# A change to a kernel

A Trainium2 kernel in Tile for eight cores. Each change is traced through the code before it is run; then its result is given, and at the end why.

## The inputs

From the reference program:

~~~python
D_MODEL = 1024
BATCH = 1
SEQ = 1024
DEPTH = 1
GRID_W = 64
CTX_LEN = 256
S5_WIDTH = D_MODEL // 2
S5_GROUP = 16
S5_GROUPS = S5_WIDTH // S5_GROUP
S5_STATE = 64
CONV_WIDTH = D_MODEL - S5_WIDTH
CONV_K = 31
MIX_WIDTH = S5_WIDTH + CONV_WIDTH
IN_COLS = S5_WIDTH + 2 * CONV_WIDTH
D_FF = 4 * D_MODEL
EPS_RMS = 1e-6
EPS_LN = 1e-5
DT_MIN = 1e-3
DT_MAX = 1e-1
kernel_name = "hybrid_s5_conformer_prefix_dit_block"
_drawn_inputs = setup_float32
def setup_float32(seed: int = 0) -> dict:
    key = jax.random.key(0)
    ks = jax.random.split(key, 26)
    f32 = jnp.float32
    G, P, H = S5_GROUPS, S5_STATE, S5_GROUP
    def nrm(k, shape, scale):
        return jax.random.normal(k, shape, f32) * scale
    return {
        'x': nrm(ks[0], (BATCH, SEQ, D_MODEL), 1.0),
        'c': nrm(ks[1], (BATCH, D_MODEL), 1.0),
        'ctx': nrm(ks[2], (BATCH, CTX_LEN, D_MODEL), 1.0),
        'c_ctx': nrm(ks[3], (D_MODEL,), 1.0),
        'ada_w': nrm(ks[4], (DEPTH, D_MODEL, 6 * D_MODEL), 0.5 * D_MODEL ** -0.5),
        'ada_b': nrm(ks[5], (DEPTH, 6 * D_MODEL), 0.01),
        'norm1_g': 1.0 + nrm(ks[6], (DEPTH, D_MODEL), 0.02),
        'w_in': nrm(ks[7], (DEPTH, D_MODEL, IN_COLS), D_MODEL ** -0.5),
        's5_lam_re': -0.5 + nrm(ks[8], (DEPTH, 2, G, P), 0.01),
        's5_lam_im': jnp.pi * jnp.arange(P, dtype=f32) + nrm(ks[9], (DEPTH, 2, G, P), 0.01),
        's5_log_dt': jax.random.uniform(ks[10], (DEPTH, 2, G), f32, math.log(DT_MIN), math.log(DT_MAX)),
        's5_b_re': nrm(ks[11], (DEPTH, 2, G, P, H), (2 * H) ** -0.5),
        's5_b_im': nrm(ks[12], (DEPTH, 2, G, P, H), (2 * H) ** -0.5),
        's5_c_re': nrm(ks[13], (DEPTH, 2, G, H, P), P ** -0.5),
        's5_c_im': nrm(ks[14], (DEPTH, 2, G, H, P), P ** -0.5),
        's5_d': nrm(ks[15], (DEPTH, G, H), 1.0),
        's5_w_glu': nrm(ks[16], (DEPTH, S5_WIDTH, S5_WIDTH), S5_WIDTH ** -0.5),
        'conv_w': nrm(ks[17], (DEPTH, CONV_K, CONV_WIDTH), CONV_K ** -0.5),
        'conv_b': nrm(ks[18], (DEPTH, CONV_WIDTH), 0.01),
        'conv_ln_g': 1.0 + nrm(ks[19], (DEPTH, CONV_WIDTH), 0.02),
        'conv_ln_b': nrm(ks[20], (DEPTH, CONV_WIDTH), 0.01),
        'w_out': nrm(ks[21], (DEPTH, MIX_WIDTH, D_MODEL), MIX_WIDTH ** -0.5),
        'norm2_g': 1.0 + nrm(ks[22], (DEPTH, D_MODEL), 0.02),
        'mlp_w1': nrm(ks[23], (DEPTH, D_MODEL, D_FF), D_MODEL ** -0.5),
        'mlp_w2': nrm(ks[24], (DEPTH, D_FF, D_MODEL), D_FF ** -0.5),
        'final_g': 1.0 + nrm(ks[25], (D_MODEL,), 0.02),
    }
def setup_float32(seed=0):
    import zlib
    import numpy as np
    out = dict(_drawn_inputs(seed))
    spreads = {}
    factors = {'ctx': 64.0,
     'c_ctx': 64.0,
     'ada_b': 3.626,
     'norm1_g': 8.0,
     's5_lam_re': 64.0,
     's5_lam_im': 34.824,
     's5_log_dt': 41.904,
     's5_b_re': 48.48,
     's5_b_im': 49.656,
     's5_c_re': 49.048,
     's5_c_im': 49.4,
     'conv_b': 30.375,
     'conv_ln_g': 30.072,
     'conv_ln_b': 58.818,
     'norm2_g': 5.96,
     'final_g': 7.992}
    for name, (base, spread) in spreads.items():
        noise = np.random.default_rng([zlib.crc32(name.encode()), seed]).standard_normal(out[name].shape)
        drawn = base * np.exp(spread * noise) if base else spread * noise
        out[name] = __import__('jax').numpy.asarray(drawn.astype(out[name].dtype))
    for name, factor in factors.items():
        out[name] = (out[name] * factor).astype(out[name].dtype)
    return out
def setup_inputs():
    return {k: jnp.asarray(v).astype(jnp.bfloat16) for k, v in setup_float32(0).items()}
~~~

## The kernel

This version passes the check below. Parts that the changes do not touch are left out, as marked.

~~~python
import math
import numpy as np
import concourse.bass as bass
from concourse import mybir
from concourse.masks import make_identity
from concourse.libnrt import PhysicalAddress, get_dma_mask_from_physical, logical_to_physical_core_id
AF = mybir.ActivationFunctionType
ALU = mybir.AluOpType
AX = mybir.AxisListType
C8 = ("core_a", "core_b", "hbm")
GRP = [list(range(8))]
NK = 80
MAGIC = 12582912.0
SPI = 3.1415925
def input_shard_spec():
    return {
        "x": (None, C8, None),
        "ctx": (None, C8, None),
        "ada_w": (None, C8, None),
        "c": (None, C8),
        "c_ctx": (C8,),
# ... lines 22 to 34 left out
def kernel(tc, ins, outs):
    nc = tc.nc
    bf, f32 = mybir.dt.bfloat16, mybir.dt.float32
    V, S, P, T = nc.vector, nc.scalar, nc.gpsimd, nc.tensor
    ld = nc.sync.dma_start
    def coll(dst, src, pat, kind="rearrange", sizes=None):
        with tc.collective(replica_groups=GRP, shared_outs=[dst], sems=1) as cc:
            (recv,) = cc.sems
            inc = cc.remote_dma_broadcast_einops(dst, src, remote_sem=recv, sizes=sizes, **{kind: pat})
            cc.wait_inc(recv, inc, acquire=[dst])
# ... lines 45 to 48 left out
    def to_partner(dst, src):
        with tc.collective(replica_groups=GRP, shared_outs=[dst], sems=2) as cc:
            slot, passed = cc.sems
            hs = cc.remote_sem_update_broadcast(passed).ins
            for arm in tc.SwitchCoreId([mybir.EngineType.Pool], n=128):
                pa, mask = target(arm, (arm.logical % 8) ^ 1)
                cc.remote_dma(dst, src, remote_sem=slot, pid=pa.pnc, routing_id=pa.rid, dma_engine_mask=mask)
            cc.wait_inc(slot, 16, acquire=[dst])
            cc.wait_inc(passed, hs.remote_sem_inc(), acquire=[dst])
    def to_root(dst, src):
        with tc.collective(replica_groups=GRP, shared_outs=[dst], sems=2) as cc:
            slot, passed = cc.sems
            hs = cc.remote_sem_update_broadcast(passed).ins
            for arm in tc.SwitchCoreId([mybir.EngineType.Pool], n=512):
                rank = arm.logical % 8
                pa, mask = target(arm, 0)
                cc.remote_dma(dst[:, rank, :], src, remote_sem=slot, pid=pa.pnc, routing_id=pa.rid, dma_engine_mask=mask)
                if rank == 0:
                    base = arm.logical - rank
                    tot = 0
                    for r in range(8):
                        ph = logical_to_physical_core_id(base + r, arm.node_id_4 & 1, trn_type="TRN2")
                        tot += bin(get_dma_mask_from_physical(ph, arm.pa.phys)).count("1")
                    cc.wait_inc(slot, tot, acquire=[dst])
            cc.wait_inc(passed, hs.remote_sem_inc(), acquire=[dst])
    with tc.sbuf_pool(name="sb", bufs=1) as sb, tc.psum_pool(name="ps", bufs=1) as pp:
        pools = {"sb": (sb, None)}
        def opened(key, side):
            m = tc.sbuf_pool(name=key, bufs=1, side=side, reuse_waits="tile")
            pools[key] = (m.__enter__(), m)
        def closed(key):
            pools.pop(key)[1].__exit__(None, None, None)
        IN = {
            "A1": "wi ada xn cxn cx aT0 aT1 aTc md1g tc_",
            "A2": "e1 e2 e3 e4 aexr aexi ET dg Cr cwr",
            "S5": "SIN COS r8 Sp gg s1 s2 tkn tk W1 WS W2 MT U V2 Vc2 Vl Vc Vh Hc cvb Yc g1 g2 Yg zs zc hz Kb",
            "W1": "w1a w1b",
            "W2": "w2",
            "L": "u0 u1 ysend yrecv yown ob hn h2 h2p",
        }
        home = {n: key for key, names in IN.items() for n in names.split()}
        def t(name, shape, dt=bf):
            key = home.get(name, "sb")
            return pools[key][0].tile(shape, dt, name=name)
        opened("A1", "left")
        opened("S5", "right")
        opened("A2", "right")
        nb = [0]
        def bank(dt=f32, tag="s", bufs=5):
            nb[0] += 1
            return pp.tile([128, 512 if dt == f32 else 1024], dt, name=f"pb{nb[0]}", tag=tag, bufs=bufs)
        def after(inst, dep):
            tc.add_manual_dep(inst.ins, dep.ins.name, mybir.DependencyInfo(mybir.DependencyClass.Sync, mybir.DependencyReason.DATA), reason="queue order")
            return inst
        def bc(ap, shape, axis):
            return ap.unsqueeze(axis).to_broadcast(shape)
        flat = lambda a: a[:].rearrange("p a h -> p (a h)")
# ... lines 106 to 109 left out
        def tt(o, a, b, op, e=V):
            return e.tensor_tensor(out=o, in0=a, in1=b, op=op)
        K17 = [128, 8, 17]
        KN = [128, 8, NK]
        ms = tc.manual_schedule()
        ms.__enter__()
        xs = t("xs", [128, 1024])
        cc_ = t("cc_", [128, 2])
        lam = t("lam", [8, 256])
        rows = t("rows", [56, 128])
        rows2 = t("rows2", [17, 128])
        dtb = t("dtb", [128, 8])
        cx = t("cx", [32, 1024])
        ada = t("ada", [128, 6144])
        wi = t("wi", [128, 8, 1536])
        Bc = t("Bc", [128, 8, 16])
        Cr = t("Cr", [64, 2, 128])
        cwr = t("cwr", [31, 128])
        dT = t("dT", [16, 4])
        wg = t("wg", [128, 4, 512])
        wo = t("wo", [128, 8, 1024])
        fg = t("fg", [128, 1024])
        wiv = ins["w_in"][0].rearrange("(k p) c -> p k c", p=128)
        vec = lambda n: ins[n][0].rearrange("(q p) -> q p", p=128)
        ncd = nc.allow_non_contiguous_dma(reason="columns")
        ncd.__enter__()
# ... lines 136 to 144 stand in the diff
        ld(out=dtb[:], in_=ins["s5_log_dt"][:].flatten().rearrange("(o n) -> o n", o=1).to_broadcast([128, 8]))
        ld(out=cx[:], in_=ins["ctx"][0])
        ld(out=wi[:, 0:4, 0:512], in_=wiv[:, 0:4, 0:512])
        ld(out=rows[0:48, :], in_=vec("ada_b"))
# ... lines 149 to 164 stand in the diff
        make_identity(nc, idn[:])
        kk = t("kk", [128, NK], f32)
        P.iota(kk[:], pattern=[[1, NK]], base=0, channel_multiplier=0, allow_small_or_imprecise_dtypes=True)
        hpi = t("hpi", [128, 1], f32)
        V.memset(hpi[:], SPI / 2)
        sgn = t("sgn", [128, 1], f32)
        V.memset(sgn[0:64], 1.0)
        V.memset(sgn[64:128], -1.0)
# ... lines 173 to 176 left out
        ips = t("ips", [128, 256])
        V.tensor_copy(out=ips[:, 0:128], in_=idn[:])
        V.tensor_copy(out=ips[:, 128:192], in_=idn[:, 64:128])
        V.tensor_scalar(out=ips[:, 192:256], in0=idn[:, 0:64], scalar1=-1.0, scalar2=None, op0=ALU.mult)
        def warm(n, src=None):
            b_ = bank(tag="w", bufs=1)
            r = jw if src is None else src
            for _ in range(n):
                T.matmul(b_[:], lhsT=jw[:, 0:128], rhs=r[:], start=True, stop=True)
# ... lines 186 to 188 left out
        junk = t("junk", [128, 1024])
        st = t("st", [128, 16], f32)
        xn = t("xn", [128, 1024])
        cxn = t("cxn", [32, 1024])
        def rstd(dst, src, n, eps, parts=128):
            V.tensor_scalar(out=dst, in0=src, scalar1=1.0 / n, scalar2=eps, op0=ALU.mult, op1=ALU.add)
            P.tensor_tensor(out=dst, in0=dst, in1=mhalf[0:parts], op=ALU.pow)
        S.activation(out=th0[:], in_=cc_[:], func=AF.Tanh, scale=0.5)
        V.scalar_tensor_tensor(out=sc[:], in0=th0[:], scalar=1.0, in1=cc_[:], op0=ALU.add, op1=ALU.mult)
        V.tensor_scalar(out=scb[:], in0=sc[:], scalar1=0.5, scalar2=None, op0=ALU.mult)
        pm = bank()
# ... lines 200 to 251 stand in the diff
        V.tensor_copy(out=col[:], in_=pr[:, 0:56])
# ... lines 253 to 258 stand in the diff
        tt(den[:], den[:], d2[:], ALU.add)
        V.reciprocal(out=den[:], in_=den[:])
        warm(4)
        m1 = t("m1", [128, 16, 2], f32)
        V.tensor_reduce(out=m1[:].rearrange("p q a -> p (q a)"), in_=md1g[:].rearrange("p r a -> p a r"), op=ALU.add, axis=AX.X)
        tt(m1[:], m1[:], bc(col[:, 0:16], [128, 16, 2], 2), ALU.add)
        sc1 = t("sc1", [128, 8, 2], f32)
        V.scalar_tensor_tensor(out=sc1[:], in0=m1[:, 8:16, :], scalar=1.0, in1=bc(col[:, 48:56], [128, 8, 2], 2), op0=ALU.add, op1=ALU.mult)
        aT = [t(f"aT{i}", [128, 4, 128]) for i in range(2)]
        aTk = lambda k: aT[k // 4][:, k % 4, :]
        aTc = t("aTc", [128, 8, 32])
        for k in range(8):
            b_, o = where(k)
            src = b_[:, 128 * o:128 * o + 128]
            if k < 6:
# ... lines 274 to 279 stand in the diff
        tc_ = t("tc_", [128, 8, 32], f32)
        tt(tc_[:], pac[:, 0:256].rearrange("p (k n) -> p k n", k=8), sc1[:, :, 1:2].to_broadcast([128, 8, 32]), ALU.mult)
        tt(aTc[:], tc_[:], m1[:, 0:8, 1:2].to_broadcast([128, 8, 32]), ALU.add)
        are, aim = sm(K17), sm(K17)
        tt(are[:], mg[:], pcs[:], ALU.mult)
        tt(aim[:], mg[:], psn[:], ALU.mult)
# ... lines 286 to 310 stand in the diff
        tt(fim[:], a1i, lre, ALU.mult)
        tt(fre[:], nre[:], lre, ALU.mult)
        tt(u2[:], nre[:], lim, ALU.mult)
        tt(fre[:], fre[:], u1[:], ALU.add)
        tt(fim[:], fim[:], u2[:], ALU.subtract)
        tt(fre[:], fre[:], den[:], ALU.mult)
# ... lines 317 to 343 stand in the diff
        tt(q1[:], Bc[:], bc(fre[:], B3, 2), ALU.mult)
        tt(q2[:], Bsw[:], bc(fim[:], B3, 2), ALU.mult)
        tt(Bb[:, :, 0:16], q1[:], q2[:], ALU.add)
# ... lines 347 to 355 stand in the diff
        dg = t("dg", [128, 31, 128])
        e3, e4 = t("e3", X4), t("e4", X4)
        WS = t("WS", [128, 8, 2, 256])
        E4 = [128, 4, 16, 16]
        SIN = t("SIN", KN, f32)
        COS = t("COS", KN, f32)
        r8 = t("r8", KN, f32)
        def et(d):
            g4 = slice(4 * d, 4 * d + 4)
            tt(e1[:, g4, 0:16], aexr[:, g4, d:d + 16], bc(Bb[:, g4, 0:16], E4, 2), ALU.mult)
            tt(e2[:, g4, 0:16], aexi[:, g4, d:d + 16], bc(Bbs[:, g4], E4, 2), ALU.mult)
            tt(ET[:, g4], e1[:, g4, 0:16], e2[:, g4, 0:16], ALU.add)
        def ws(d, es):
            for gd in range(4 * d, 4 * d + 4):
                b_ = bank()
                for b in range(2):
                    T.matmul(b_[:, 256 * b:256 * b + 256], lhsT=ET[:, gd, 8 - 8 * b:16 - 8 * b].rearrange("p s h -> p (s h)"), rhs=ips[:], start=True, stop=True)
                dst = WS[:, gd].rearrange("p a b -> p (a b)")
                if es[gd % 4] == "S":
                    S.copy(out=dst, in_=b_[:])
                else:
                    V.tensor_copy(out=dst, in_=b_[:])
# ... lines 378 to 401 stand in the diff
        S.copy(out=U[:, :, 160:192], in_=puc[:, 0:128].rearrange("p (g c) -> p g c", g=4))
        hz = t("hz", [128, 8, 64])
        i_hz = V.scalar_tensor_tensor(out=hz[:].rearrange("p s f -> p (s f)"), in0=tg[:], scalar=1.0, in1=pv[:], op0=ALU.add, op1=ALU.mult)
        Vh = t("Vh", [128, 8, 64])
# ... lines 406 to 419 stand in the diff
        def smm(d):
            bs = bank(), bank()
            for w in range(2):
                for g in range(4):
                    for b in range(2):
                        rhs = U[:, g, b:160:2] if d == 0 else U[:, g, 190 + b:30 + b:-2]
                        T.matmul(bs[w][:, NK * g:NK * g + NK], lhsT=WS[:, 4 * d + g, b, 128 * w:128 * w + 128], rhs=rhs, start=(b == 0), stop=(b == 1))
            return bs
        def scan(d, bs):
            g4 = slice(4 * d, 4 * d + 4)
            fl = lambda a: a[:, g4].rearrange("p a c -> p (a c)")
            tt(fl(s1), bs[0][:, 0:4 * NK], fl(COS), ALU.mult)
            tt(fl(s2), bs[1][:, 0:4 * NK], fl(SIN), ALU.mult)
            tt(fl(Sp), fl(s1), fl(s2), ALU.add)
            V.tensor_tensor_scan(out=fl(gg), data0=fl(r8), data1=fl(Sp), initial=0.0, op0=ALU.mult, op1=ALU.add)
            cs = slice(15, 79) if d == 0 else slice(78, 14, -1)
# ... lines 436 to 446 stand in the diff
            o = pk[32 * g:32 * g + 32]
            tp = dict(tile_position=(0, 32 * g))
            l0, l1 = Bb[:, g, :], Bb[:, 4 + g, :]
            T.matmul(o[:, 256:496], lhsT=l0, rhs=W1[:, g, 1:16, :], start=True, stop=True, **tp)
            T.matmul(o[:, 0:240], lhsT=l1, rhs=W1[:, 4 + g, 1:16, :], start=True, stop=True, **tp)
            T.matmul(o[:, 240:256], lhsT=l0, rhs=W1[:, g, 0, :], start=True, stop=False, **tp)
            T.matmul(o[:, 240:256], lhsT=l1, rhs=W1[:, 4 + g, 16, :], start=False, stop=False, **tp)
            T.matmul(o[:, 240:256], lhsT=dD[:, g, :], rhs=idn[:, 0:16], start=False, stop=True, **tp)
        Kb = t("Kb", [128, 496])
# ... lines 456 to 492 stand in the diff
        Hc = t("Hc", [128, 4, 128])
        S.copy(out=Hc[:].rearrange("p a b -> p (a b)"), in_=phc[:, 0:512])
        W2 = t("W2", [128, 8, 256])
        def w2mm(q):
            b_ = bank()
            for i in range(2):
                gd = 2 * q + i
# ... lines 500 to 515 stand in the diff
            for i in range(2):
                g = 2 * q + i
                o = py[0:64, 256 * i:256 * i + 256]
                T.matmul(o, lhsT=g1[:, g, :], rhs=W1[:, g, 1:17, :], start=True, stop=False)
                T.matmul(o, lhsT=g2[:, g, :], rhs=W2[:, g, :], start=False, stop=False)
                T.matmul(o, lhsT=g1[:, 4 + g, :], rhs=W1[:, 4 + g, 0:16, :], start=False, stop=False)
                T.matmul(o, lhsT=g2[:, 4 + g, :], rhs=W2[:, 4 + g, :], start=False, stop=False)
                T.matmul(o, lhsT=U[:, g, 32:160:2], rhs=MT[:, g, 128:384], start=False, stop=False)
                T.matmul(o, lhsT=U[:, g, 33:160:2], rhs=MT[:, g, 0:256], start=False, stop=True)
# ... lines 525 to 556 stand in the diff
        V.bn_stats(out=bst[:], in_=Tcf)
        V.bn_aggr(out=mv[:], in_=bst[:])
# ... lines 559 to 602 stand in the diff
        for k in range(8):
            T.transpose(ph[k // 4][:, 128 * (k % 4):128 * (k % 4) + 128], hn[:, 128 * k:128 * k + 128], idn[:])
        for k in range(4):
# ... lines 606 to 611 stand in the diff
            us.append(u)
            for q in range(4):
                b_ = bank()
                for i in range(4):
                    f = 4 * q + i
                    for k in range(8):
                        T.matmul(b_[:, 128 * i:128 * i + 128], lhsT=w1[f // 8][:, k, 128 * (f % 8):128 * (f % 8) + 128], rhs=src[:, k, :], start=(k == 0), stop=(k == 7))
                ra = pools["L"][0].tile([128, 512], bf, name=f"ur{who}{q}", tag="ur", bufs=2)[:]
                S.activation(out=ra, in_=b_[:], func=AF.Relu)
# ... lines 621 to 624 left out
        for who in (1, 0):
            bb = [bank(tag="acc", bufs=2) for _ in range(2)]
# ... lines 627 to 629 left out
            for h in range(2):
                hs = slice(512 * h, 512 * h + 512)
                if who == 1:
                    S.copy(out=ysend[:, hs], in_=bb[h][:])
                else:
                    V.tensor_tensor(out=yown[:, hs], in0=bb[h][:], in1=yrecv[:, hs], op=ALU.add)
            if who == 1:
                to_partner(yrecv[:], ysend[:])
        V.tensor_tensor(out=yown[:], in0=yown[:], in1=G2[:], op=ALU.mult)
        V.tensor_tensor(out=h_[:], in0=h_[:], in1=yown[:], op=ALU.add)
        S.activation(out=junk[:], in_=h_[:], func=AF.Square, accum_out=st[:, 8:9])
        rstd(st[:, 9:10], st[:, 8:9], 1024, 1e-6)
        ob = t("ob", [128, 1024])
        V.scalar_tensor_tensor(out=ob[:], in0=h_[:], scalar=st[:, 9:10], in1=fg[:], op0=ALU.mult, op1=ALU.mult)
        F = w1[0][:].rearrange("p a b -> p (a b)")[:, 0:8192].rearrange("p (d f) -> p d f", d=8)
        to_root(F, ob[:])
        for d in range(8):
            ld(out=outs[0][0][128 * d:128 * d + 128], in_=F[:, d, :])
        closed("L")
        closed("W1")
        closed("W2")
        closed("S5")
        ms.__exit__(None, None, None)
~~~

## The check

Each version is built for the chip and then run in the instruction-level simulator with its race detector on. The run must end, and the outputs must be finite and agree with the reference within bounds. A version can fail by a data race, a semaphore race, a deadlock, NaN or inf, wrong values, a read of memory that it has not written, or a refusal by the build. The simulator fills memory that was never written with NaN and refuses most reads of bytes that still belong to an earlier tile. Tile gives a tile its slot at its first write; tiles of one tag take their slots in the order in which the code first writes them, while other ready work may be reordered; a deadlock over slots is found when the kernel is built.

## Change 1, to the kernel above

~~~diff
--- before.py
+++ after.py
@@ -136,9 +136,10 @@
         w1v = ins["mlp_w1"][0].rearrange("(k p) f -> p k f", p=128)
         wov = ins["w_out"][0].rearrange("(k p) c -> p k c", p=128)
         w2v = ins["mlp_w2"][0].rearrange("(k p) c -> p k c", p=128)
-        S.dma_start(out=ada[:, 0:2048], in_=ins["ada_w"][0][:, 0:2048])
+        S.dma_start(out=cc_[:, 1:2], in_=ins["c_ctx"].rearrange("(p o) -> p o", o=1))
         ld(out=cc_[:, 0:1], in_=ins["c"][0].rearrange("(p o) -> p o", o=1))
-        ld(out=cc_[:, 1:2], in_=ins["c_ctx"].rearrange("(p o) -> p o", o=1))
+        for h in range(2):
+            ld(out=ada[:, 1024 * h:1024 * h + 1024], in_=ins["ada_w"][0][:, 1024 * h:1024 * h + 1024])
         ld(out=xs[:], in_=ins["x"][0])
         ld(out=lam[:, 0:64], in_=ins["s5_lam_re"][0].rearrange("d g p -> (d g) p"))
         ld(out=lam[:, 128:192], in_=ins["s5_lam_im"][0].rearrange("d g p -> (d g) p"))
@@ -149,16 +150,18 @@
         ld(out=rows[48:56, :], in_=vec("norm1_g"))
         ld(out=Bc[0:64], in_=ins["s5_b_re"][0].rearrange("d g p h -> p (d g) h"))
         ld(out=Bc[64:128], in_=ins["s5_b_im"][0].rearrange("d g p h -> p (d g) h"))
-        l_wis = ld(out=wi[:, 4:8, 0:512], in_=wiv[:, 4:8, 0:512])
         ld(out=Cr[:, :, 0:64], in_=ins["s5_c_re"][0].rearrange("d g h p -> (g h) d p"))
         ld(out=Cr[:, :, 64:128], in_=ins["s5_c_im"][0].rearrange("d g h p -> (g h) d p"))
         ld(out=cwr[:, 0:64], in_=ins["conv_w"][0])
-        for h in range(2):
-            l_ = ld(out=wi[:, 4 * h:4 * h + 4, 1024:1536], in_=wiv[:, 4 * h:4 * h + 4, 1024:1536])
+        l_wis = ld(out=wi[:, 4:8, 0:512], in_=wiv[:, 4:8, 0:512])
+        for c0 in (1024, 512):
+            for h in range(2):
+                ld(out=wi[:, 4 * h:4 * h + 4, c0:c0 + 512], in_=wiv[:, 4 * h:4 * h + 4, c0:c0 + 512])
         P.dma_start(out=dT[:], in_=ins["s5_d"][0].rearrange("g h -> h g"))
         th0 = t("th0", [128, 2], f32)
         mhalf = t("mhalf", [128, 1], f32)
         V.memset(mhalf[:], -0.5)
+        S.activation(out=th0[:, 0:1], in_=mhalf[:], func=AF.Tanh)
         jw = t("jw", [128, 512])
         V.memset(jw[:], 0.0)
         idn = t("idn", [128, 128])
@@ -200,52 +203,52 @@
         for q in range(16):
             T.matmul(pm[:, 2 * q:2 * q + 2], lhsT=ada[:, 128 * q:128 * q + 128], rhs=scb[:], start=True, stop=True)
         dt_ = sm()
-        S.activation(out=dt_[:], in_=dtb[:], func=AF.Exp)
         md1 = t("md1", [128, 32], f32)
         md1g = t("md1g", [128, 8, 32], f32)
         i_md1 = V.tensor_copy(out=md1[:], in_=pm[:, 0:32])
         after(l_wis, i_md1)
         coll(md1g[:], md1[:], "R p a -> S p R a", kind="repeat")
+        S.activation(out=junk[:, 0:512], in_=xs[:, 0:512], func=AF.Square, accum_out=st[:, 0:1])
+        S.activation(out=dt_[:], in_=dtb[:], func=AF.Exp)
+        V.scalar_tensor_tensor(out=junk[:, 512:1024], in0=xs[:, 512:1024], scalar=1.0, in1=xs[:, 512:1024], op0=ALU.mult, op1=ALU.mult, accum_out=st[:, 10:11])
         V.tensor_copy(out=lam[:, 64:128], in_=lam[:, 0:64])
         V.tensor_copy(out=lam[:, 192:256], in_=lam[:, 128:192])
         prl = bank(bf)
         for q in range(2):
             T.transpose(prl[:, 8 * q:8 * q + 8], lam[:, 128 * q:128 * q + 128], idn[0:8, 0:8])
         warm(6)
-        S.activation(out=junk[:], in_=xs[:], func=AF.Square, accum_out=st[:, 0:1])
-        S.activation(out=junk[0:32], in_=cx[:], func=AF.Square, accum_out=st[0:32, 1:2])
+        S.activation(out=cxn[:], in_=cx[:], func=AF.Square, accum_out=st[0:32, 1:2])
         lcol = t("lcol", [128, 16], f32)
         V.tensor_copy(out=lcol[:], in_=prl[:, 0:16])
+        tt(st[:, 0:1], st[:, 0:1], st[:, 10:11], ALU.add)
+        rstd(st[:, 2:3], st[:, 0:1], 1024, 1e-6)
         lre, lim = lcol[:, 0:8], lcol[:, 8:16]
         lrd, th = sm(), sm()
         tt(lrd[:], lre, dt_[:], ALU.mult)
         tt(th[:], lim, dt_[:], ALU.mult)
         mg = sm(K17)
         tt(mg[:], bc(lrd[:], K17, 2), bc(kk[:, 0:17], K17, 1), ALU.mult)
+        V.tensor_scalar(out=xn[:], in0=xs[:], scalar1=st[:, 2:3], scalar2=None, op0=ALU.mult)
         V.tensor_scalar(out=th[:], in0=th[:], scalar1=1.0 / (2 * math.pi), scalar2=None, op0=ALU.mult)
         S.activation(out=mg[:], in_=mg[:], func=AF.Exp)
-        rstd(st[:, 2:3], st[:, 0:1], 1024, 1e-6)
         def reduce_turns(x, tmp, e=V):
             e.tensor_scalar(out=tmp, in0=x, scalar1=MAGIC, scalar2=MAGIC, op0=ALU.add, op1=ALU.subtract)
             tt(x, x, tmp, ALU.subtract, e)
         pt, ptn = sm(K17), sm(K17)
         tt(pt[:], bc(th[:], K17, 2), bc(kk[:, 0:17], K17, 1), ALU.mult)
         reduce_turns(pt[:], ptn[:])
-        V.tensor_scalar(out=xn[:], in0=xs[:], scalar1=st[:, 2:3], scalar2=None, op0=ALU.mult)
         pa_ = [bank(bf), bank(bf)]
         where = lambda k: (pa_[0], k) if k < 6 else (pa_[1], k - 6)
         for k in range(8):
             b_, o = where(k)
             T.transpose(b_[:, 128 * o:128 * o + 128], xn[:, 128 * k:128 * k + 128], idn[:])
         psn, pcs, pab = sm(K17), sm(K17), sm(K17)
-        S.activation(out=psn[:], in_=pt[:], func=AF.Sin, scale=2 * SPI)
-        S.activation(out=pab[:], in_=pt[:], func=AF.Abs)
-        S.activation(out=pcs[:], in_=pab[:], func=AF.Sin, scale=-2 * SPI, bias=hpi[:])
         rstd(st[0:32, 3:4], st[0:32, 1:2], 1024, 1e-6, 32)
         V.tensor_scalar(out=cxn[:], in0=cx[:], scalar1=st[0:32, 3:4], scalar2=None, op0=ALU.mult)
         s1, s2 = t("s1", KN, f32), t("s2", KN, f32)
         tk, tkn = s1, s2
         tt(tk[:], pt[:, :, 16:17].to_broadcast(KN), bc(kk[:], KN, 1), ALU.mult, P)
+        reduce_turns(tk[:], tkn[:], P)
         pr = bank(bf)
         T.transpose(pr[:, 0:56], rows[0:56], idn[0:56, 0:56])
         col = t("col", [128, 56], f32)
@@ -253,6 +256,14 @@
         pac = bank(bf)
         for k in range(8):
             T.transpose(pac[:, 32 * k:32 * k + 32], cxn[:, 128 * k:128 * k + 128], idn[0:32, 0:32])
+        pbc = bank()
+        T.matmul(pbc[:, 0:128], lhsT=ips[:, 128:256], rhs=flat(Bc), start=True, stop=True)
+        pc = bank(bf)
+        for d in range(2):
+            T.transpose(pc[:, 64 * d:64 * d + 64], Cr[:, d, :], idn[0:64, 0:64])
+        prw = bank(bf)
+        V.tensor_copy(out=cwr[:, 64:128], in_=cwr[:, 0:64])
+        T.transpose(prw[:, 0:31], cwr[:], idn[0:31, 0:31])
         den, d2, nre, fre, fim, u1, u2 = sm(), sm(), sm(), sm(), sm(), sm(), sm()
         tt(den[:], lre, lre, ALU.mult)
         tt(d2[:], lim, lim, ALU.mult)
@@ -274,6 +285,15 @@
                 V.tensor_scalar(out=aTk(k), in0=src, scalar1=sc1[:, k, 0:1], scalar2=m1[:, k, 0:1], op0=ALU.mult, op1=ALU.add)
             else:
                 S.activation(out=aTk(k), in_=src, func=AF.Identity, scale=sc1[:, k, 0:1], bias=m1[:, k, 0:1])
+        S.activation(out=psn[:], in_=pt[:], func=AF.Sin, scale=2 * SPI)
+        S.activation(out=pab[:], in_=pt[:], func=AF.Abs)
+        S.activation(out=pcs[:], in_=pab[:], func=AF.Sin, scale=-2 * SPI, bias=hpi[:])
+        Bsw = t("Bsw", [128, 8, 16])
+        S.activation(out=flat(Bsw), in_=pbc[:, 0:128], func=AF.Copy, scale=-1.0)
+        Cc = t("Cc", [128, 8, 16])
+        S.activation(out=flat(Cc), in_=pc[:, 0:128], func=AF.Copy, scale=sgn[:])
+        cw = t("cw", [128, 31])
+        S.copy(out=cw[:], in_=prw[:, 0:31])
         pz = bank()
         for i, k in enumerate((0, 1, 2, 3, 4, 6, 5, 7)):
             T.matmul(pz[:], lhsT=aTk(k), rhs=wi[:, k, 0:512], start=(i == 0), stop=(i == 7))
@@ -286,25 +306,16 @@
         X4 = [128, 8, 17, 16]
         H4 = [128, 4, 17, 16]
         aexr, aexi = t("aexr", X4), t("aexi", X4)
-        S.copy(out=aexr[:, 0:4], in_=bc(are[:, 0:4], H4, 3))
         P.tensor_copy(out=aexi[:, 0:4], in_=bc(aim[:, 0:4], H4, 3))
         zs = t("zs", [128, 8, 64])
-        i_zs = V.tensor_copy(out=zs[:].rearrange("p s f -> p (s f)"), in_=pz[:])
+        i_zs = S.copy(out=zs[:].rearrange("p s f -> p (s f)"), in_=pz[:])
+        S.copy(out=aexr[:, 0:4], in_=bc(are[:, 0:4], H4, 3))
         Vl = t("Vl", [128, 8, 64])
         coll(Vl[:], zs[:], "R (c j) S f -> S (R c) j f", sizes={"j": 8})
-        S.copy(out=aexr[:, 4:8], in_=bc(are[:, 4:8, ::-1], H4, 3))
         P.tensor_copy(out=aexi[:, 4:8], in_=bc(aim[:, 4:8, ::-1], H4, 3))
         pzc = bank()
         for k in range(8):
             T.matmul(pzc[0:32, :], lhsT=aTc[:, k, :], rhs=wi[:, k, 0:512], start=(k == 0), stop=(k == 7))
-        pbc = bank()
-        T.matmul(pbc[:, 0:128], lhsT=ips[:, 128:256], rhs=flat(Bc), start=True, stop=True)
-        pc = bank(bf)
-        for d in range(2):
-            T.transpose(pc[:, 64 * d:64 * d + 64], Cr[:, d, :], idn[0:64, 0:64])
-        prw = bank(bf)
-        V.tensor_copy(out=cwr[:, 64:128], in_=cwr[:, 0:64])
-        T.transpose(prw[:, 0:31], cwr[:], idn[0:31, 0:31])
         a1i = aim[:, :, 1]
         V.tensor_scalar(out=nre[:], in0=are[:, :, 1], scalar1=1.0, scalar2=None, op0=ALU.subtract)
         tt(u1[:], a1i, lim, ALU.mult)
@@ -317,27 +328,23 @@
         tt(fim[:], fim[:], den[:], ALU.mult)
         zc = t("zc", [32, 8, 64])
         i_zc = S.copy(out=zc[:].rearrange("p s f -> p (s f)"), in_=pzc[0:32, :])
+        pcs2 = bank()
+        T.matmul(pcs2[:, 0:128], lhsT=ips[:, 128:256], rhs=flat(Cc), start=True, stop=True)
+        Csw = t("Csw", [128, 8, 16])
         Vc = t("Vc", [32, 8, 64])
-        Bsw = t("Bsw", [128, 8, 16])
-        V.tensor_scalar(out=flat(Bsw), in0=pbc[:, 0:128], scalar1=-1.0, scalar2=None, op0=ALU.mult)
-        Cc = t("Cc", [128, 8, 16])
-        V.tensor_scalar(out=flat(Cc), in0=pc[:, 0:128], scalar1=sgn[:], scalar2=None, op0=ALU.mult)
-        cw = t("cw", [128, 31])
-        V.tensor_copy(out=cw[:], in_=prw[:, 0:31])
         coll(Vc[:], zc[:], "R (c j) S f -> S (R c) j f", sizes={"j": 8})
         pg, pv = bank(tag="acc", bufs=2), bank(tag="acc", bufs=2)
         for k in range(8):
             T.matmul(pg[:], lhsT=aTk(k), rhs=wi[:, k, 1024:1536], start=(k == 0), stop=(k == 7))
-        for h in range(2):
-            l_ = ld(out=wi[:, 4 * h:4 * h + 4, 512:1024], in_=wiv[:, 4 * h:4 * h + 4, 512:1024])
-            after(l_, (i_zs, i_zc)[h])
         ld(out=rows2[0:4, :], in_=vec("conv_ln_g"))
         ld(out=rows2[4:8, :], in_=vec("conv_ln_b"))
         ld(out=rows2[8:9, 0:64], in_=ins["conv_b"][:])
         ld(out=rows2[8:9, 64:128], in_=ins["conv_b"][:])
         ld(out=rows2[9:17, :], in_=vec("norm2_g"))
         for h in range(4):
-            ld(out=ada[:, 2048 + 1024 * h:3072 + 1024 * h], in_=ins["ada_w"][0][:, 2048 + 1024 * h:3072 + 1024 * h])
+            l_ = ld(out=ada[:, 2048 + 1024 * h:3072 + 1024 * h], in_=ins["ada_w"][0][:, 2048 + 1024 * h:3072 + 1024 * h])
+            if h == 0:
+                after(l_, i_zc)
         B3 = [128, 8, 16]
         q1, q2, q3, q4 = sm(B3), sm(B3), sm(B3), sm(B3)
         Bbs = t("Bbs", B3)
@@ -347,9 +354,6 @@
         tt(q3[:], Bsw[:], bc(fre[:], B3, 2), ALU.mult)
         tt(q4[:], Bc[:], bc(fim[:], B3, 2), ALU.mult)
         tt(Bbs[:], q3[:], q4[:], ALU.subtract)
-        reduce_turns(tk[:], tkn[:])
-        pcs2 = bank()
-        T.matmul(pcs2[:, 0:128], lhsT=ips[:, 128:256], rhs=flat(Cc), start=True, stop=True)
         ET = t("ET", [128, 8, 16, 16])
         W1 = t("W1", X4)
         e1, e2 = t("e1", X4), t("e2", X4)
@@ -378,24 +382,27 @@
         for d in range(2):
             P.tensor_tensor(out=e3[:, 4 * d:4 * d + 4], in0=aexr[:, 4 * d:4 * d + 4], in1=bc(Cc[:, 4 * d:4 * d + 4], H4, 2), op=ALU.mult)
         S.activation(out=SIN[:], in_=tk[:], func=AF.Sin, scale=2 * SPI)
-        S.activation(out=tk[:], in_=tk[:], func=AF.Abs)
+        S.copy(out=aexr[:, 4:8], in_=bc(are[:, 4:8, ::-1], H4, 3))
+        V.scalar_tensor_tensor(out=tk[:], in0=tk[:], scalar=-1.0, in1=tk[:], op0=ALU.mult, op1=ALU.max)
+        S.copy(out=flat(Csw), in_=pcs2[:, 0:128])
         S.activation(out=COS[:], in_=tk[:], func=AF.Sin, scale=-2 * SPI, bias=hpi[:])
         S.activation(out=th0[:, 0:1], in_=mhalf[:], func=AF.Gelu_apprx_tanh)
         tg = t("tg", [128, 512])
         S.activation(out=tg[:], in_=pg[:], func=AF.Tanh, scale=0.5)
         et(0)
+        ws(0, "SVSV")
         V2 = t("V2", [128, 4, 8, 16])
         Vc2 = t("Vc2", [32, 4, 8, 16])
         V.tensor_copy(out=V2[:, :, ::-1, :].rearrange("p g j h -> p j g h"), in_=Vl[:].rearrange("p j (g h) -> p j g h", g=4))
         V.tensor_copy(out=Vc2[:, :, ::-1, :].rearrange("p g j h -> p j g h"), in_=Vc[:].rearrange("p j (g h) -> p j g h", g=4))
-        for k in range(8):
-            T.matmul(pv[:], lhsT=aTk(k), rhs=wi[:, k, 512:1024], start=(k == 0), stop=(k == 7))
-        ws(0, "SSVS")
         pu, puc = bank(bf), bank(bf)
         for g in range(4):
             T.transpose(pu[:, 128 * g:128 * g + 128], V2[:, g].rearrange("p j h -> p (j h)"), idn[:])
         for g in range(4):
             T.transpose(puc[:, 32 * g:32 * g + 32], Vc2[:, g].rearrange("p j h -> p (j h)"), idn[0:32, 0:32])
+        for k in range(8):
+            T.matmul(pv[:], lhsT=aTk(k), rhs=wi[:, k, 512:1024], start=(k == 0), stop=(k == 7))
+        tt(e4[:], aexi[:], bc(Csw[:], X4, 2), ALU.mult)
         U = t("U", [128, 4, 192])
         V.tensor_copy(out=U[:, :, 32:160], in_=pu[:, 0:512].rearrange("p (g c) -> p g c", g=4))
         S.copy(out=U[:, :, 0:32], in_=puc[:, 0:128].rearrange("p (g c) -> p g c", g=4))
@@ -406,14 +413,8 @@
         coll(Vh[:], hz[:], "R (c j) S f -> S (R c) j f", sizes={"j": 8})
         for h in range(2):
             P.affine_select(out=dg[:, 16 * h:16 + 15 * h], in_=bc(cw[:, 16 * h:16 + 15 * h], [128, 16 - h, 128], 2), pattern=[[0, 16 - h], [-1, 128]], compare_op=ALU.is_equal, fill=0.0, base=0, channel_multiplier=1)
+        tt(W1[:], e3[:], e4[:], ALU.add)
         et(1)
-        ws(1, "SSSS")
-        S.copy(out=r8[:], in_=mg[:, :, 16:17].to_broadcast(KN))
-        V.memset(r8[:, :, 0:1], 0.0)
-        Csw = t("Csw", [128, 8, 16])
-        V.tensor_copy(out=flat(Csw), in_=pcs2[:, 0:128])
-        tt(e4[:], aexi[:], bc(Csw[:], X4, 2), ALU.mult)
-        tt(W1[:], e3[:], e4[:], ALU.add)
         Sp = t("Sp", KN, f32)
         gg = t("gg", KN, f32)
         g1, g2 = t("g1", [128, 8, 64]), t("g2", [128, 8, 64])
@@ -436,11 +437,8 @@
             tt(g2[:, g4], gg[:, g4, cs], SIN[:, g4, cs], ALU.mult, P)
             tt(g1[:, g4], gg[:, g4, cs], COS[:, g4, cs], ALU.mult)
         bs0 = smm(0)
-        scan(0, bs0)
-        prc = bank(bf)
-        T.transpose(prc[:, 0:17], rows2[:], idn[0:17, 0:17])
-        lcl = t("lcl", [128, 17], f32)
-        V.tensor_copy(out=lcl[:], in_=prc[:, 0:17])
+        S.copy(out=r8[:], in_=mg[:, :, 16:17].to_broadcast(KN))
+        V.memset(r8[:, :, 0:1], 0.0)
         tt(dD[0:16], bc(idn[0:16, 0:32], [16, 4, 32], 1), bc(dT[:], [16, 4, 32], 2), ALU.mult)
         pk = bank()
         for g in range(4):
@@ -456,37 +454,46 @@
         i_kb = S.copy(out=Kb[:], in_=pk[:, 0:496])
         kd = nc.dram_tensor("kdram", [128, 496], bf)
         S.dma_start(out=kd[:, :], in_=Kb[:])
-        bs1 = smm(1)
+        scan(0, bs0)
         pm2 = bank()
         for q in range(32):
             T.matmul(pm2[:, q:q + 1], lhsT=ada[:, 2048 + 128 * q:2176 + 128 * q], rhs=scb[:, 0:1], start=True, stop=True)
-        scan(1, bs1)
         md2 = t("md2", [128, 32], f32)
-        i_md2 = V.tensor_copy(out=md2[:], in_=pm2[:, 0:32])
+        i_md2 = S.copy(out=md2[:], in_=pm2[:, 0:32])
         md2g = t("md2g", [128, 8, 32], f32)
         coll(md2g[:], md2[:], "R p a -> S p R a", kind="repeat")
-        ld(out=wg[:], in_=ins["s5_w_glu"][0].rearrange("(k p) c -> p k c", p=128))
+        ws(1, "SSSS")
+        prc = bank(bf)
+        T.transpose(prc[:, 0:17], rows2[:], idn[0:17, 0:17])
+        lcl = t("lcl", [128, 17], f32)
+        V.tensor_copy(out=lcl[:], in_=prc[:, 0:17])
+        lch = t("lch", [128, 8], f32)
+        V.tensor_scalar(out=lch[:], in0=lcl[:, 0:8], scalar1=0.5, scalar2=None, op0=ALU.mult)
+        closed("A1")
+        opened("W1", "left")
+        w1 = [t("w1a", [128, 8, 1024]), t("w1b", [128, 8, 1024])]
+        def w1load(q, n=256):
+            c = n * q
+            return ld(out=w1[c // 1024][:, :, c % 1024:c % 1024 + n], in_=w1v[:, :, c:c + n])
+        paced = []
+        def pace(l_):
+            if len(paced) >= 2:
+                after(l_, paced[-2])
+            paced.append(l_)
+        for h in range(2):
+            pace(ld(out=wg[:, 2 * h:2 * h + 2], in_=ins["s5_w_glu"][0].rearrange("(k p) c -> p k c", p=128)[:, 2 * h:2 * h + 2]))
+        after(paced[0], i_hz)
+        for q in range(8):
+            pace(ld(out=wo[:, q, :], in_=wov[:, q, :]))
+        for q in range(2):
+            pace(w1load(q, 128))
         MT = t("MT", [128, 4, 384])
         for g in range(4):
             src = kd[32 * g:32 * g + 16, 0:384]
             src = bass.AP(tensor=src.tensor, offset=src.offset, ap=[[16, 8], [496, 16], [1, 384]])
             ld(out=MT[:, g, :], in_=src)
-        closed("A1")
-        opened("W1", "left")
-        w1 = [t("w1a", [128, 8, 1024]), t("w1b", [128, 8, 1024])]
-        def w1load(q):
-            return ld(out=w1[q // 4][:, :, 256 * (q % 4):256 * (q % 4) + 256], in_=w1v[:, :, 256 * q:256 * q + 256])
-        paced = []
-        def pace(l_):
-            if len(paced) >= 2:
-                after(l_, paced[-2])
-            paced.append(l_)
-        for q in range(4):
-            pace(ld(out=wo[:, 2 * q:2 * q + 2, :], in_=wov[:, 2 * q:2 * q + 2, :]))
-        pace(ld(out=fg[:], in_=ins["final_g"].rearrange("(o n) -> o n", o=1).to_broadcast([128, 1024])))
-        for q in range(8):
-            pace(w1load(q))
-        ncd.__exit__(None, None, None)
+        for q in range(2, 10):
+            pace(w1load(q, 128))
         phc = bank(bf)
         for q in range(4):
             T.transpose(phc[:, 128 * q:128 * q + 128], Vh[:, 2 * q:2 * q + 2, :].rearrange("p j f -> p (j f)"), idn[:])
@@ -500,16 +507,37 @@
                 w0 = 1 if gd < 4 else 0
                 T.matmul(b_[:, 256 * i:256 * i + 256], lhsT=ips[:, 128:256], rhs=W1[:, gd, w0:w0 + 16, :], start=True, stop=True)
             S.copy(out=W2[:, 2 * q:2 * q + 2].rearrange("p a t -> p (a t)"), in_=b_[:])
-        for q in range(4):
-            w2mm(q)
         pcv = bank(tag="acc", bufs=2)
         pcv3 = pcv[:].rearrange("p (a b) -> p a b", a=4)
         taps = [0] + [o for m in range(1, 16) for o in (m, -m)]
-        for i, o in enumerate(taps):
+        def tap(i):
+            o = taps[i]
             r0, n = max(0, -o), 16 - abs(o)
             T.matmul(pcv3[:, :, 8 * r0:8 * (r0 + n)], lhsT=dg[:, o + 15, :], rhs=Hc[:, :, 8 * (r0 + o):8 * (r0 + o + n)], start=(i == 0), stop=(i == 30))
+        bs1 = smm(1)
+        for i in range(16):
+            tap(i)
+        for q in range(4):
+            w2mm(q)
+        for i in range(16, 31):
+            tap(i)
         cvb = t("cvb", [128, 4, 128])
         i_cvb = S.activation(out=cvb[:].rearrange("p a b -> p (a b)"), in_=pcv[:], func=AF.Identity, scale=0.5, bias=lcl[:, 8:9])
+        scan(1, bs1)
+        pct = bank(bf)
+        for q in range(4):
+            T.transpose(pct[:, 128 * q:128 * q + 128], cvb[:, q, :], idn[:])
+        Yc = t("Yc", [128, 8, 64])
+        i_yc = V.tensor_copy(out=Yc[:].rearrange("p j f -> p (j f)"), in_=pct[:, 0:512])
+        Tc = t("Tc", [128, 8, 64])
+        coll(Tc[:], Yc[:], "R (S c) j f -> S (c j) R f", sizes={"j": 8})
+        m2 = t("m2", [128, 32], f32)
+        V.tensor_reduce(out=m2[:], in_=md2g[:].rearrange("p r a -> p a r"), op=ALU.add, axis=AX.X)
+        tt(m2[:], m2[:], col[:, 16:48], ALU.add)
+        sc2 = t("sc2", [128, 8], f32)
+        V.scalar_tensor_tensor(out=sc2[:], in0=m2[:, 16:24], scalar=1.0, in1=lcl[:, 9:17], op0=ALU.add, op1=ALU.mult)
+        m2b = t("m2b", [128, 32])
+        V.tensor_copy(out=m2b[:], in_=m2[:])
         Yg = t("Yg", [64, 16, 64])
         for q in range(2):
             py = bank()
@@ -525,32 +553,33 @@
             i_yg = S.activation(out=Yg[:, :, 32 * q:32 * q + 32].rearrange("p t (g h) -> p g t h", g=2), in_=py[0:64].rearrange("p (g t h) -> p g t h", g=2, t=16), func=AF.Gelu_apprx_tanh)
         Tt = t("Tt", [128, 8, 64])
         coll(Tt[:], Yg[:], "R (S c) j f -> S (c j) R f", sizes={"j": 16})
-        pct = bank(bf)
-        for q in range(4):
-            T.transpose(pct[:, 128 * q:128 * q + 128], cvb[:, q, :], idn[:])
-        Yc = t("Yc", [128, 8, 64])
-        i_yc = V.tensor_copy(out=Yc[:].rearrange("p j f -> p (j f)"), in_=pct[:, 0:512])
-        Tc = t("Tc", [128, 8, 64])
-        coll(Tc[:], Yc[:], "R (S c) j f -> S (c j) R f", sizes={"j": 8})
         closed("A2")
         opened("W2", "right")
         w2 = t("w2", [128, 16, 1024])
+        for q in range(5, 8):
+            pace(w1load(q))
+        pace(ld(out=fg[:], in_=ins["final_g"].rearrange("(o n) -> o n", o=1).to_broadcast([128, 1024])))
         for q in range(8):
             pace(ld(out=w2[:, 2 * q:2 * q + 2, :], in_=w2v[:, 2 * q:2 * q + 2, :]))
-        m2 = t("m2", [128, 32], f32)
-        V.tensor_reduce(out=m2[:], in_=md2g[:].rearrange("p r a -> p a r"), op=ALU.add, axis=AX.X)
-        tt(m2[:], m2[:], col[:, 16:48], ALU.add)
-        sc2 = t("sc2", [128, 8], f32)
-        V.scalar_tensor_tensor(out=sc2[:], in0=m2[:, 16:24], scalar=1.0, in1=lcl[:, 9:17], op0=ALU.add, op1=ALU.mult)
-        m2b = t("m2b", [128, 32])
-        V.tensor_copy(out=m2b[:], in_=m2[:])
+        ncd.__exit__(None, None, None)
         G1, G2 = t("G1", [128, 1024]), t("G2", [128, 1024])
-        for dst, base, f in ((G1, 0, 0.5), (G2, 24, 1.0)):
+        for dst, base, f in ((G1, 0, 0.5),):
             for h in range(2):
                 b_ = bank()
                 for k in range(4):
                     T.matmul(b_[:, 128 * k:128 * k + 128], lhsT=m2b[:, base + 4 * h + k:base + 4 * h + k + 1].to_broadcast([128, 128]), rhs=idn[:], start=True, stop=True)
                 S.activation(out=dst[:, 512 * h:512 * h + 512], in_=b_[:], func=AF.Copy, scale=f)
+        for k in range(8):
+            tt(wo[:, k, :], wo[:, k, :], G1[:], ALU.mult)
+        po = [bank(tag="acc", bufs=2) for _ in range(2)]
+        for h in range(2):
+            T.matmul(po[h][:], lhsT=idn[:], rhs=xs[:, 512 * h:512 * h + 512], start=True, stop=False)
+        def proj(ks, last):
+            for h in range(2):
+                for k in ks:
+                    T.matmul(po[h][:], lhsT=mix[:, k, :], rhs=wo[:, k, 512 * h:512 * h + 512], start=False, stop=(last and k == ks[-1]))
+        mix = t("mix", [128, 8, 128])
+        flt = lambda a, lo, hi: a[:, lo:hi, :].rearrange("p a b -> p (a b)")
         Tcf = Tc[:].rearrange("p r f -> p (r f)")
         bst = t("bst", [128, 6], f32)
         mv = t("mv", [128, 2], f32)
@@ -559,44 +588,41 @@
         rstd(st[:, 4:5], mv[:, 1:2], 1, 1e-5)
         cn = t("cn", [128, 512])
         V.tensor_scalar(out=cn[:], in0=Tcf, scalar1=mv[:, 0:1], scalar2=st[:, 4:5], op0=ALU.subtract, op1=ALU.mult)
-        pcb = bank(bf)
+        pcb = [bank(bf), bank(bf)]
         for c in range(4):
-            T.transpose(pcb[:, 128 * c:128 * c + 128], cn[:, 128 * c:128 * c + 128], idn[:])
-        mix = t("mix", [128, 8, 128])
+            for b_ in pcb:
+                T.transpose(b_[:, 128 * c:128 * c + 128], cn[:, 128 * c:128 * c + 128], idn[:])
         lnv, lnt = t("lnv", [128, 4, 128]), t("lnt", [128, 4, 128])
         for c in range(4):
-            V.tensor_scalar(out=lnv[:, c, :], in0=pcb[:, 128 * c:128 * c + 128], scalar1=lcl[:, c:c + 1], scalar2=lcl[:, 4 + c:5 + c], op0=ALU.mult, op1=ALU.add)
-        S.activation(out=lnt[:], in_=lnv[:], func=AF.Tanh, scale=0.5)
-        V.scalar_tensor_tensor(out=mix[:, 4:8, :].rearrange("p a b -> p (a b)"), in0=lnt[:].rearrange("p a b -> p (a b)"), scalar=1.0,
-                               in1=lnv[:].rearrange("p a b -> p (a b)"), op0=ALU.add, op1=ALU.mult)
+            S.activation(out=lnt[:, c, :], in_=pcb[1][:, 128 * c:128 * c + 128], func=AF.Tanh, scale=lch[:, c:c + 1], bias=lch[:, 4 + c:5 + c])
+            V.tensor_scalar(out=lnv[:, c, :], in0=pcb[0][:, 128 * c:128 * c + 128], scalar1=lcl[:, c:c + 1], scalar2=lcl[:, 4 + c:5 + c], op0=ALU.mult, op1=ALU.add)
+        for c in (0, 2):
+            V.scalar_tensor_tensor(out=flt(mix, 4 + c, 6 + c), in0=flt(lnt, c, c + 2), scalar=1.0, in1=flt(lnv, c, c + 2), op0=ALU.add, op1=ALU.mult)
         pgt = bank(bf)
         Tf = Tt[:].rearrange("p r f -> p (r f)")
         for c in range(4):
             T.transpose(pgt[:, 128 * c:128 * c + 128], Tf[:, 128 * c:128 * c + 128], idn[:])
         gT = t("gT", [128, 4, 128])
-        V.tensor_copy(out=gT[:].rearrange("p a b -> p (a b)"), in_=pgt[:, 0:512])
-        pq = bank()
+        S.copy(out=gT[:].rearrange("p a b -> p (a b)"), in_=pgt[:, 0:512])
+        pq = [bank(), bank()]
         for c in range(4):
             for k in range(4):
-                T.matmul(pq[:, 128 * c:128 * c + 128], lhsT=wg[:, k, 128 * c:128 * c + 128], rhs=gT[:, k, :], start=(k == 0), stop=(k == 3))
+                T.matmul(pq[c // 2][:, 128 * (c % 2):128 * (c % 2) + 128], lhsT=wg[:, k, 128 * c:128 * c + 128], rhs=gT[:, k, :], start=(k == 0), stop=(k == 3))
+        proj((4, 5, 6, 7), False)
         tq = t("tq", [128, 4, 128])
-        S.activation(out=tq[:].rearrange("p a b -> p (a b)"), in_=pq[:], func=AF.Tanh, scale=0.5)
-        V.scalar_tensor_tensor(out=mix[:, 0:4, :].rearrange("p a b -> p (a b)"), in0=tq[:].rearrange("p a b -> p (a b)"), scalar=1.0,
-                               in1=gT[:].rearrange("p a b -> p (a b)"), op0=ALU.add, op1=ALU.mult)
+        for c in (0, 2):
+            S.activation(out=flt(tq, c, c + 2), in_=pq[c // 2][:, 0:256], func=AF.Tanh, scale=0.5)
+            V.scalar_tensor_tensor(out=flt(mix, c, c + 2), in0=flt(tq, c, c + 2), scalar=1.0, in1=flt(gT, c, c + 2), op0=ALU.add, op1=ALU.mult)
         opened("L", "left")
+        proj((0, 1, 2, 3), True)
         h_ = t("h_", [128, 1024], f32)
-        for h in range(2):
-            b_ = bank()
-            for i, k in enumerate((4, 5, 6, 7, 0, 1, 2, 3)):
-                T.matmul(b_[:], lhsT=mix[:, k, :], rhs=wo[:, k, 512 * h:512 * h + 512], start=(i == 0), stop=(i == 7))
-            hs = h_[:, 512 * h:512 * h + 512]
-            V.tensor_tensor(out=hs, in0=b_[:], in1=G1[:, 512 * h:512 * h + 512], op=ALU.mult)
-            V.tensor_tensor(out=hs, in0=hs, in1=xs[:, 512 * h:512 * h + 512], op=ALU.add)
-            S.activation(out=junk[:, 512 * h:512 * h + 512], in_=hs, func=AF.Square, accum_out=st[:, 5 + h:6 + h])
+        S.activation(out=junk[:, 0:512], in_=po[0][:], func=AF.Square, accum_out=st[:, 5:6])
+        S.activation(out=junk[:, 512:1024], in_=po[1][:], func=AF.Square, accum_out=st[:, 6:7])
         V.tensor_tensor(out=st[:, 5:6], in0=st[:, 5:6], in1=st[:, 6:7], op=ALU.add)
         rstd(st[:, 7:8], st[:, 5:6], 1024, 1e-6)
         hn = t("hn", [128, 1024])
-        V.tensor_scalar(out=hn[:], in0=h_[:], scalar1=st[:, 7:8], scalar2=None, op0=ALU.mult)
+        V.tensor_scalar(out=hn[:, 0:512], in0=po[0][:], scalar1=st[:, 7:8], scalar2=None, op0=ALU.mult)
+        S.activation(out=hn[:, 512:1024], in_=po[1][:], func=AF.Copy, scale=st[:, 7:8])
         ph = [bank(bf), bank(bf)]
         h2a = t("h2", [128, 8, 128])
         h2p = t("h2p", [128, 8, 128])
@@ -606,6 +632,13 @@
             V.tensor_scalar(out=h2a[:, k, :], in0=ph[0][:, 128 * k:128 * k + 128], scalar1=sc2[:, k:k + 1], scalar2=m2[:, 8 + k:9 + k], op0=ALU.mult, op1=ALU.add)
             i_h2 = S.activation(out=h2a[:, 4 + k, :], in_=ph[1][:, 128 * k:128 * k + 128], func=AF.Identity, scale=sc2[:, 4 + k:5 + k], bias=m2[:, 12 + k:13 + k])
         to_partner(h2p[:], h2a[:])
+        V.tensor_copy(out=h_[:, 0:512], in_=po[0][:])
+        S.copy(out=h_[:, 512:1024], in_=po[1][:])
+        for h in range(2):
+            b_ = bank()
+            for k in range(4):
+                T.matmul(b_[:, 128 * k:128 * k + 128], lhsT=m2b[:, 24 + 4 * h + k:25 + 4 * h + k].to_broadcast([128, 128]), rhs=idn[:], start=True, stop=True)
+            S.copy(out=G2[:, 512 * h:512 * h + 512], in_=b_[:])
         us = []
         for who, src in ((0, h2a), (1, h2p)):
             u = t(f"u{who}", [128, 16, 128])
~~~

### Trace

1. The diff, hunk by hunk.
 - Loads: `cc_` column 1 moves to the ACT queue; `ada[:, 0:2048]` becomes two SP loads; the four `wi` loads of columns 512 to 1535 are issued together.
 - `th0[:, 0:1]` gets an early Tanh of `mhalf`.
 - RMS of `xs`: half on S into `st[:, 0:1]`, half on V into `st[:, 10:11]`. The square of `cx` goes into `cxn`.
 - `reduce_turns(tk)` moves to Pool. `pbc`, `pc`, `prw` (tag "s") move before the `aT` loop. `psn`, `pab`, `pcs`, `Bsw`, `Cc`, `cw` move to S after it.
 - `zs` goes to S. The two copies into `aexr` move. `pcs2` moves up.
 - Abs of `tk` becomes a V max; `Csw`, `e4`, `W1`, `r8`, `ws` and both scans move.
 - `A1` closes earlier; `w1`, `wg`, `wo` loads get new pieces; `lch` is new.
 - `bs1`, `tap` and `w2mm` interleave; `Yc`/`Tc` and `m2` move up.
 - `wo` is scaled by `G1`; `po` (tag "acc") accumulates x plus the projection; `pcb` and `pq` become two banks; `G2` is built late.

2. Is `ada[:, 0:2048]` complete? h = 0 gives 0 to 1023, h = 1 gives 1024 to 2047. The matmuls q = 0 to 15 read 128q to 128q + 127, ending at 2047. Closed.

3. Do the RMS halves add up? S writes `junk[:, 0:512]` with its sum in `st[:, 0:1]`; V writes `junk[:, 512:1024]` with its sum in `st[:, 10:11]`; `tt(st[:, 0:1], st[:, 0:1], st[:, 10:11], ALU.add)` precedes `rstd`. `st` has 16 fp32 columns. The Trainium skill does not say what `accum_out` of this two-tensor form folds with, so a small doubt stays here.

4. Does `reduce_turns(tk[:], tkn[:], P)` suit Pool? `tk` and `tkn` are `s1` and `s2`, SBUF fp32; no PSUM operand appears. Both Pool operations follow the Pool write of `tk`, and Tile adds the waits.

5. PSUM tag "s" has five slots. At the first write of `prw`, the tiles with later readers are `pa_[0]` and `pa_[1]` (read in the `aT` loop), `pac` (read by `tc_`), `pbc` (read by `Bsw`) and `pc` (read by `Cc`). That is five, so `prw` is a sixth. Is it a cycle? `pa_[0]` is freed by the V reads for k = 0 to 5, which need `sc1` and `m1`, thus `md1g` and `col`. `md1g` comes from the collective on `md1`; `col` comes from `pr`, transposed before. Neither needs a TensorE instruction behind the `prw` transpose. The V work ahead of them (`cwr` copy, `den`, `m1`) does not either. So the transpose only waits late, provided that the builder lets those reads go ahead, as other ready work may. At `pz`, `Bsw`, `Cc` and `cw` have freed three more. No cycle is visible, though the margin is gone here.

6. Other tag counts. `pcs2` is read by `Csw` before `ws(0, "SVSV")`. `bs0` (2) with `pk` gives 3; `bs1` (2) with one `w2mm` bank gives 3; `pcb` (2) is read before `pgt` and `pq` (2). Tag "acc": `pg` and `pv` are read by `tg` and `hz` before `pcv` and `po` need both slots; `po` is read last by the `h_` copies, written before `bb`. All within limits.

7. Who writes `aexr` before each read? `aexr` is [128, 8, 17, 16] in `A2`. The first half: `S.copy(out=aexr[:, 0:4], in_=bc(are[:, 0:4], H4, 3))` now follows `i_zs`, well ahead of its readers. The second half: the line after the first `coll(Vl...)`, `S.copy(out=aexr[:, 4:8], ...)`, is removed, and its only replacement stands after `S.activation(out=SIN[:], ...)`. Just above that SIN line the context reads `for d in range(2):` and `P.tensor_tensor(out=e3[:, 4 * d:4 * d + 4], in0=aexr[:, 4 * d:4 * d + 4], ...)`. Trip d = 0 reads groups 0 to 3, written. Trip d = 1 reads groups 4 to 7, and no printed line has written them yet.

8. Could anything else fill groups 4 to 7? `P.tensor_copy` at both places writes `aexi`, not `aexr`. The left-out lines all stand before the tile exists or after the reader. Could Tile move the copy ahead? Its dependences follow code order: the later S.copy becomes a write after the Pool read and must wait for it. So on every schedule Pool reads the unwritten half. `A2` is opened at the start on the right side, above `S5`, with no earlier pool there, so those bytes were never written and hold the simulator's NaN. The consequence would run on: `tt(W1[:], e3[:], e4[:], ALU.add)`, then `W2`, `pk` and `py`.

9. `et(1)` reads `aexr[:, 4:8]` after the new copy, and `et(0)` uses groups 0 to 3; both are fine. The fault is only in `e3`, d = 1.

10. `w1` coverage: 128-column pieces q = 0 to 9 reach column 1279; 256-column pieces q = 5 to 7 cover 1280 to 2047. q = 7 ends `w1a` at 1023, and q = 8 starts `w1b` at 0. Complete.

11. `closed("A1")` now follows the `pm2` matmuls, the last readers of `ada`; `aT` and `wi` were last read by `pv`. No later line names an A1 tile.

12. `po`: `start=True` by the identity matmul clears its own bank, and each h has its own bank, so no other group clears its bits (the Trainium skill's PSUM page: the clear covers one 2 KiB bank). `proj((4, 5, 6, 7), False)` follows the writes of `mix[:, 4:8]`; `proj((0, 1, 2, 3), True)` follows `mix[:, 0:4]`. `G1` rows are all alike, so scaling the columns of `wo` equals scaling the product.

13. Ranking. The build has one tight place, step 5, where no cycle was found. Certain on every schedule is step 7: Pool is expected to read `aexr[:, 4:8]` before any write, met in the middle of the run, before any output could show NaN. The forecast is a read of never-written memory, with NaN as its other face.

Verdict before the run: it reads memory that it has not written, or goes out of bounds (chance of passing: 3 in 100).

### Result

The version read memory that it had not written, or went out of bounds.

~~~text
concourse.bass_interp.WorkerFailure: Worker process crashed during simulation: 3 (exit code 1), 5 (exit code 1), 6 (exit code 1), 7 (exit code 1), 8 (exit code 1)
Worker 3 raised RuntimeError: Attempt to read data for sbuf tensor aexr_352 (id: 71) accessed memory that's uninitialized
(The other workers' errors are in this exception's `raised`, and on stderr.)
~~~

## Trying a fix

Steps 7 and 8 found it. Worker 3's message names tensor aexr_352, the tile `aexr`; its uninitialized part is groups 4 to 7, read by `e3` at d = 1. The repair puts the SIN activation and the copy ahead of that loop, keeping both engines' own orders.

~~~diff
--- before.py
+++ after.py
@@ -380,8 +380,8 @@
                 else:
                     V.tensor_copy(out=dst, in_=b_[:])
+        S.activation(out=SIN[:], in_=tk[:], func=AF.Sin, scale=2 * SPI)
+        S.copy(out=aexr[:, 4:8], in_=bc(are[:, 4:8, ::-1], H4, 3))
         for d in range(2):
             P.tensor_tensor(out=e3[:, 4 * d:4 * d + 4], in0=aexr[:, 4 * d:4 * d + 4], in1=bc(Cc[:, 4 * d:4 * d + 4], H4, 2), op=ALU.mult)
-        S.activation(out=SIN[:], in_=tk[:], func=AF.Sin, scale=2 * SPI)
-        S.copy(out=aexr[:, 4:8], in_=bc(are[:, 4:8, ::-1], H4, 3))
         V.scalar_tensor_tensor(out=tk[:], in0=tk[:], scalar=-1.0, in1=tk[:], op0=ALU.mult, op1=ALU.max)
         S.copy(out=flat(Csw), in_=pcs2[:, 0:128])
~~~

The d = 1 multiply now depends on the copy that fills `aexr[:, 4:8]`, so it waits for written data. SIN needs only `tk`, whose Pool writes come earlier, and the copy needs only `are`; neither waits for `e3`, so no cycle arises. No tile, bank or byte is added. The remaining risk is a later fault that the early stop hid, such as rounding in `wo` scaled by `G1` or a race near the end. Chance of passing: 77 in 100.

The patched version passed the check.

The run confirms that filling `aexr[:, 4:8]` before the `e3` loop mends the fault, and that the rest of change 1 passes with it; the patched version was not run on a chip. The patch cures the fault. It gives up the overlap of the d = 1 multiply with the `SIN` activation, behind which the copy stands on S. The copy alone, placed above the loop and the activation, would be another place.

## Why change 1 failed

The deciding rule is how Tile tracks accesses to a tile: dependences follow program order, so a copy written below a read must wait for that read and cannot feed it. The kernel before the change was protected by having the copy above the loop.

A chip would be harmed too. Groups 4 to 7 of `e3` would hold products of leftover SBUF bytes, and the late copy does not recompute `e3`.

The trace in hindsight. The forecast was right. Step 7 decided it; step 8 closed the escape that the scheduler might lift the copy. Step 1 is loose where it says that `psn`, `pab` and `pcs` move to S: they stood on S before the change, and only their place in the code changed.

Recounted: five "s" tiles are live when `prw` becomes the sixth; `w1` pieces of 128 reach column 1279, and those of 256 start at 1280.

Step 5 rested on a guess about the builder. The failing version reached simulation, so no slot cycle was found in its build. The small doubt in step 3 over `accum_out` is settled for the simulator by the patched version, which keeps those lines and agrees with the reference within the bounds. The patched version showed no second fault.

To carry over. When a change moves a write of part of a tile to a later place, list every reader of that slice between the old and the new place, running loops over slices to their last trip.
